# A change to a kernel

A Trainium2 kernel in raw Bass. Each change is traced through the code before it is run; then its result is given, and at the end why.

## The inputs

From the reference program:

~~~python
D_MODEL = 1024
BATCH = 1
SEQ = 256
DEPTH = 2
RMS_EPS = 1e-6
D_FF = 2816
SSD_WIDTH = D_MODEL
SSD_HEADDIM = 64
SSD_HEADS = SSD_WIDTH // SSD_HEADDIM
SSD_GROUPS = 2
SSD_HPG = SSD_HEADS // SSD_GROUPS
SSD_STATE = 128
SSD_CONV = 5
SSD_CHUNK = 128
SSD_XBC = SSD_WIDTH + 2 * SSD_GROUPS * SSD_STATE
MLA_HEADS = 8
MLA_Q_LORA = D_MODEL // 4
MLA_KV_LORA = D_MODEL // 8
MLA_NOPE = 64
MLA_ROPE = 32
MLA_QK = MLA_NOPE + MLA_ROPE
MLA_V = 64
MLA_WIDTH = MLA_HEADS * MLA_V
ROPE_BASE = 10000.0
ATTN_BLOCK = 128
CONV_WIDTH = D_MODEL // 2
CONV_GROUPS = 8
CONV_K = 3
D_MIX = SSD_WIDTH + MLA_WIDTH + CONV_WIDTH
IN_SIZES = (SSD_WIDTH, SSD_XBC, 2 * SSD_HEADS, MLA_Q_LORA, MLA_KV_LORA, MLA_ROPE, CONV_WIDTH, CONV_WIDTH, CONV_WIDTH)
D_IN = SSD_WIDTH + SSD_XBC + 2 * SSD_HEADS + MLA_Q_LORA + MLA_KV_LORA + MLA_ROPE + 3 * CONV_WIDTH
A_HEADS = 8
A_HEAD_DIM = 64
A_V_DIM = 2 * A_HEAD_DIM
A_WIDTH = A_HEADS * A_V_DIM
B_HEADS = 8
B_QK_DIM = 64
B_V_DIM = 128
CHUNK = 64
def setup_inputs(seed=0):
    out = dict(first_inputs(seed))
    for name, value in second_inputs(seed + 1).items():
        if name != "x":
            out[name + "_2"] = value
    return out
def setup_inputs(seed=0):
    import zlib
    import numpy as np
    out = dict(_drawn_inputs(seed))
    spreads = {}
    factors = {'mla_q_head_norm': 2.903,
     'norm_g_2': 7.29,
     'q_norm_g_2': 8.0,
     'k_norm_g_2': 8.0,
     'lambda_qk_2': 4.959,
     'attn_norm_g_2': 8.0,
     'conv_b_2': 31.373,
     'igate_b_2': 64.0,
     'mlstm_norm_g_2': 8.0}
    for name, (base, spread) in spreads.items():
        noise = np.random.default_rng([zlib.crc32(name.encode()), seed]).standard_normal(out[name].shape)
        drawn = base * np.exp(spread * noise) if base else spread * noise
        out[name] = __import__('jax').numpy.asarray(drawn.astype(out[name].dtype))
    for name, factor in factors.items():
        out[name] = (out[name] * factor).astype(out[name].dtype)
    return out
~~~

## The kernel

This version passes the check below. Parts that the changes do not touch are left out, as marked.

~~~python
from contextlib import ExitStack
import concourse.bass as bass
import numpy as np
from concourse import mybir
F32 = mybir.dt.float32
F32R = mybir.dt.float32r
I32 = mybir.dt.int32
ALU = mybir.AluOpType
ACT = mybir.ActivationFunctionType
AX = mybir.AxisListType
D = 1024
S = 256
# ... lines 13 to 34 left out
    at, out = 0, {}
# ... lines 36 to 43 left out
def constants():
# ... lines 45 to 49 left out
    neg = np.where(i[None, :] <= i[:, None], 0.0, -1e30).astype(np.float32)
    mk = np.concatenate([le, np.ones((128, 128), np.float32), le], 1) / np.float32(8)
# ... lines 52 to 78 left out
        for key in keys:
# ... lines 80 to 82 left out
    def up(self, name, *keys):
        return self._step(name, 1, keys)
    def landed(self, name, *keys):
        return self._step(name, 16, keys)
    def at(self, name, key):
        if self.known:
            return self.sem(name), self.value[name, key]
        return self.sem(name), 1
    def now(self, name):
        return self.sem(name), self.count.get(name, 0)
# ... lines 93 to 98 left out
    def wait_ge(self, sem, value):
        if self.met.get(id(sem), 0) < value:
            self.eng.wait_ge(sem, value)
            self.met[id(sem)] = value
# ... lines 103 to 105 left out
    def then_inc(self, sem, n):
        return self
    def wait_ge(self, sem, value):
        return self
# ... lines 110 to 114 left out
    def __init__(self, key, name, l, ks, step, c0, w, kind, src, pairs=None, after=()):
        self.key, self.name, self.l, self.c0, self.w = key, name, l, c0, w
        self.kind, self.src, self.pairs, self.after = kind, src, pairs, after
# ... lines 118 to 120 left out
WORK = {
# ... lines 122 to 128 left out
    "seg": "P78 A61 V90", "apply": "P45", "fin_y": "V148 A64", "fin_var": "V16 G147", "fin_norm": "A72",
    "conv2": "A51 V100", "cn_sq": "A106", "cn_a": "P60 A215 V176", "cn_b": "P43 V42", "cn_split": "A49 V48",
    "flip_x": "P44 A94 V96", "flip_lat": "P44 A94 V96", "flip_mo": "P44 A94 V96", "flip_ys": "P44 A94 V96",
    "flip_hb": "P44 A94 V96", "flip_oa": "P44 A94 V96", "flip_h": "P44 A60 V69", "flip_u": "P44 A60 V69",
    "evict_gate": "A128", "evict_up": "V142", "evict_down": "V137", "evict_sm": "A124", "evict_z": "A128", "evict_uq": "A107",
    "evict_ukv": "A126", "evict_xbc": "V130", "evict_ch": "V130", "evict_pr": "V130", "evict_yc": "V130",
# ... lines 135 to 144 stand in the diff
}
TABLE = {
    "decay0": "exp", "decay3": "log", "ex": "exp", "sc": "exp", "seg": "exp", "cn_a": "sqrt", "conv_silu": "silu",
    "evict_gate": "silu", "evict_z": "silu", "rope": "sin", "chain0": "exp", "chain7": "exp", "lam0": "exp", "mse": "exp",
    "as": "exp", "hconv_silu": "silu", "evict_az": "silu", "evict_bz": "silu", "evict_bo": "sigmoid", "evict_ga": "sigmoid",
# ... lines 150 to 170 left out
class Order:
# ... lines 172 to 175 left out
        self.at = {e: 0 for e in "PAVG"}
# ... lines 177 to 193 left out
        for i, st in enumerate(stages):
# ... lines 195 to 258 left out
        best, when, first = None, NEVER, NEVER
# ... lines 260 to 301 left out
        n, when = len(lin.blocks), self.at["P"]
# ... lines 303 to 337 left out
    def run(self, lins):
        while lins:
            whens = [self.start(lin) for lin in lins]
            early = min(whens)
            at = next(n for n, w in enumerate(whens) if w <= early + self.give)
            if not self.turn(whens[at]):
                assert early < NEVER, lins[at].key
                self.block(lins[at], whens[at])
                lins = [lin for lin in lins if len(lin.blocks) < len(lin.parts)]
# ... lines 347 to 363 left out
    def ffn(self, i, l, which):
# ... lines 365 to 369 left out
        for j in range(6):
# ... lines 371 to 374 left out
            up = Lin(("up", i, j), f + "w_up", l, list(range(8)), 2, c0, w, "tok", ("x", i),
                     after=before + [("evict", ("gate", i, j))])
# ... lines 377 to 383 left out
    def mix(self, i, l):
# ... lines 385 to 387 left out
        def lin(name, c0, w=512, kind="tok", more=(), after=(), pairs=None):
            if kind == "feat":
                after = [("rows", i), *after]
            return Lin((name, i, *more), "w_in", l, list(range(8)), 2, c0, w, kind, ("x", i), pairs, after)
        def rows():
# ... lines 393 to 521 left out
        lats = [Lin((name, i, n), "mla_w_" + name, l, ks, 2, c0, w, "tok", ("lat", i), pairs=[(4, 5), (6, 7), (2, 3)],
                    after=[("lat_sq", i, 1)])
# ... lines 524 to 537 left out
    def hyb(self, i, l):
        self.banks([(4, 5), (6, 7)], (0, 1, 2, 3))
        self.add("hyb_load", i)
        def lin(name, c0, n=(), kind="tok", w=512, step=2, after=()):
            if kind == "feat":
                after = [("rows", i), *after]
            return Lin((name, i, *n), "w_in_2", l, list(range(8)), step, c0, w, kind, ("x", i), after=after)
        def rows():
# ... lines 546 to 553 left out
            self.go(self.steps([[("rope2", i)]]))
# ... lines 555 to 557 left out
        def hconv(g):
# ... lines 559 to 593 left out
        def hq(j, n):
# ... lines 595 to 600 left out
            yield [("hq_rope", i, j, n)]
            yield [("hq_norm", i, j, n)]
            yield [("qkf", i, j, 4 * n + c) for c in (0, 2)]
        def diff_head(h):
            for j in range(2):
                yield "qkf", i, j, h // 2 * 2
# ... lines 607 to 612 stand in the diff
                yield "av", i, h - 2
            yield [("at", i, h)]
            if h < 6:
                self.go(diff_head(h + 2))
            yield "evict", ("va", i, h // 4)
            yield "qkf", i, 0, 6
# ... lines 619 to 637 left out
        self.run([lin("bqk", 4608, (1,), "feat")])
        for n in range(2):
            for j in range(2):
                self.run([lin("aqk", 1024 * j + 512 * n, (j, n))])
        for n in range(2):
            self.run([lin("bv", 5120 + 512 * n, (n,))])
# ... lines 644 to 650 stand in the diff
            self.run([lin("az", 3072 + 512 * n, (n,), after=[("qkf", i, 1, 4), ("qkf", i, 1, 6)])])
        for n in range(2):
            self.run([lin("ga", 8208 + 512 * n, (n,), after=[("bz_mul", i, 0), ("bz_mul", i, 1)])])
        for n in range(2):
            self.run([lin("gb", 9232 + 512 * n, (n,), after=[("hb_y", i, 0), ("hb_y", i, 1)])])
        for n in range(2):
            self.run([Lin(("wb", i, n), "w_out_b_2", l, list(range(8)), 2, 512 * n, 512, "tok", ("hb", i),
                          after=[("evict", ("gb", i, n))])])
        for n in range(2):
            self.new_x(i + 1, n)
        wa = [Lin(("wa", i, n), "w_out_a_2", l, list(range(8)), 2, 512 * n, 512, "tok", ("oa", i),
                  after=[("evict", ("ga", i, n)), ("evict", ("wb", i, n))]) for n in range(2)]
        wo = [Lin(("wo", i, n), "w_o_2", l, list(range(8)), 2, 512 * n, 512, "tok", ("u", i)) for n in range(2)]
        self.run([*wa, *wo])
class Kernel:
# ... lines 666 to 670 left out
        self.w_at, at = [], 0
        for lin, kk, _, _ in self.blocks:
            self.w_at.append(at)
            at += 128 * len(kk) * lin.w
        self.bank, self.stats, self.stat_at = {}, {}, {}
# ... lines 676 to 683 left out
    def arena(self, name, shape, at, dt=F32, base=None):
# ... lines 685 to 690 left out
    def allocate(self):
        self.top = (self.nc.sbuf_base + 31) // 32 * 32
        self.X = self.fixed("X", [128, 2, D])
        self.xn_at = self.top
# ... lines 695 to 718 left out
        self.EYER, self.TO, self.FROM = self.R[:, 0:128], self.R[:, 384:400], self.R[:, 400:416]
        self.CUT = self.R[:, 128:384].rearrange("p (d s) -> p d s", d=2)
        self.PS = [self.ctx.enter_context(self.nc.psum_tensor(f"bank{i}", [128, 512], F32)) for i in range(8)]
        mk = lambda n, s, a, dt=F32, base=None: self.arena(n, s, a, dt, base)
# ... lines 723 to 725 left out
        self.QTQ, _ = mk("QTQ", [96, 8, S], 0)
        self.QTK, _ = mk("QTK", [96, 8, S], 16384)
# ... lines 728 to 735 left out
        self.QKX, _ = mk("QKX", [128, 3104], m)
# ... lines 737 to 739 left out
        self.LN, _ = mk("LN", [128, 2, 2, 128], m)
# ... lines 741 to 747 left out
        self.RS, _ = mk("RS", [128, S], m)
# ... lines 749 to 756 left out
        self.SQ1, _ = mk("SQ1", [128, 1536], 8192)
# ... lines 758 to 761 left out
        self.ET, _ = mk("ET", [128, 4, 512], 32768)
        self.STT, x = mk("STT", [128, 2, 512], 32768)
        self.XDD, x = mk("XDD", [128, D], x)
        assert x <= xc
        self.XK, x = mk("XK", [128, 2, D], xc)
# ... lines 767 to 784 stand in the diff
        self.HTB, _ = mk("HTB", [128, 4096], h, F32R)
        self.BC, h = mk("BC", [128, 8, S], h)
        self.VB, h = mk("VB", [128, 2, 8, 130], h)
        self.GB, _ = mk("GB", [128, 2, D], h)
# ... lines 789 to 794 stand in the diff
        self.SQB, _ = mk("SQB", [128, 2, D], h)
        self.E2, h = mk("E2", [128, 3, 384], h)
        self.G2, h = mk("G2", [128, 5, S], h)
        self.SQ, _ = mk("SQ", [128, 2, D], 0, base=self.xn_at)
        self.POS, _ = mk("POS", [128, 4], 6016, I32, base=self.xn_at)
    def col(self, name, l, i=0, n=1):
        at = COL_AT[name, l] + i
        return self.COL[:, at:at + n]
    def row(self, name, l, n):
        at = ROW_AT[name, l]
# ... lines 805 to 807 left out
    def stat(self, key, n):
        kind = STAGES[key[1]][0]
        key = (kind, key[0], *key[2:])
        if key not in self.stats:
            self.stats[key] = self.stat_at.get(kind, 0)
            self.stat_at[kind] = self.stats[key] + n
            assert self.stat_at[kind] <= 288
        return self.ST[:, self.stats[key]:self.stats[key] + n]
# ... lines 816 to 820 left out
        lin, kk = self.blocks[j][:2]
# ... lines 822 to 869 left out
class PE:
    def __init__(self, k, e):
        self.k, self.e, self.w = k, e, Waits(e)
        self.up, self.at, self.now = k.sig.up, k.sig.at, k.sig.now
# ... lines 874 to 891 left out
    def tbank(self, key, name, event):
        self.nt += 1
        b = self.tset[self.nt % len(self.tset)]
        self.k.bank[key] = b
        self.bank_free(b)
        self.emptied[b] = (name, event)
        return b, self.k.PS[b]
    def tr(self, out, in_, rows=128):
        return self.e.transpose(out, in_, self.k.EYE[0:rows, 0:rows])
    def mm(self, out, lhs, rhs, start, stop):
        return self.e.matmul(out, lhs, rhs, start=start, stop=stop, skip_group_check=True)
# ... lines 903 to 906 left out
    def block(self, j):
        k, w = self.k, self.w
        lin, kk, first, last = k.blocks[j]
        _, hi, lo = k.split_of(j)
# ... lines 911 to 938 left out
        ps = self.k.PS[lin.pair[half]]
# ... lines 940 to 957 left out
    def flip(self, src, i, c0, n):
        k, w = self.k, self.w
        rows = [k.rows_of(src, c) for c in range(c0, c0 + n)]
        b, ps = self.tbank(("flip", src, i, c0), "left", (src, i, c0))
# ... lines 962 to 982 left out
    def rows(self, i):
        k, w = self.k, self.w
        dst = k.RBC if STAGES[i][0] == "mix" else k.RBC2
        b, ps = self.tbank(("rows", i), "rows_act", i)
# ... lines 987 to 993 left out
        b, ps = self.tbank(("cn", i), "cn_act", (i, "var"))
# ... lines 995 to 1001 left out
        b, ps = self.tbank(("cn", i, c), "cn_dve", (i, c))
# ... lines 1003 to 1007 left out
        b, ps = self.tbank(("qkt", i, g), "qkt_act", (i, g))
# ... lines 1009 to 1017 left out
        b, ps = self.tbank(("sc", i, h), "sc_act", (i, h))
# ... lines 1019 to 1024 left out
        b, ps = self.tbank(("pt", i, h), "pt_act", (i, h))
# ... lines 1026 to 1045 left out
        b, ps = self.tbank(("cum", i), "cum_dve", i)
# ... lines 1047 to 1057 left out
        b, ps = self.tbank(("ex", i), "ex_act", i)
# ... lines 1059 to 1066 left out
        b, ps = self.tbank(("xs", i, t, c), "xs_act", (i, t, c))
# ... lines 1068 to 1073 left out
        b, ps = self.tbank(("btk", i), "btk_act", i)
# ... lines 1075 to 1081 left out
        b, ps = self.tbank(("cbm", i), "cbm_act", i)
# ... lines 1083 to 1091 left out
        b, ps = self.tbank(("state", i, d, g), "state_act", (i, d, g))
# ... lines 1093 to 1098 left out
        b, ps = self.tbank(("fin", i, t, g), "fin_dve", (i, t, g, 0))
# ... lines 1100 to 1102 left out
    def seg(self, i, n):
        k, w = self.k, self.w
        g, t, q = n // 8, n // 4 % 2, n % 4
        b, bank = self.tbank(("seg", i, n), "et_act", (i, n))
        ps = bank[:, :].rearrange("p (d x s) -> p d x s", d=2, x=2)
# ... lines 1108 to 1133 left out
        b, ps = self.tbank(("ift", i), "if_dve", (i, "out"))
# ... lines 1135 to 1153 left out
    def qkf(self, i, j, c):
        k, w = self.k, self.w
        src = (k.QH, k.AZ)[j]
        b, ps = self.tbank(("qkf", i, j, c), "qkf_act", (i, j, c))
        for t in range(2):
            w.wait_ge(*self.at("hq_dve", (i, j, c // 4)))
        for x in range(2):
            for t in range(2):
                m = self.tr(ps[:, 256 * x + 128 * t:256 * x + 128 * t + 128], src[:, t, 128 * (c + x):128 * (c + x) + 128])
# ... lines 1163 to 1178 stand in the diff
        w.wait_ge(*self.at("chain_dve", (i, "lb")))
        w.wait_ge(*self.at("chain_act", (i, 6)))
        w.wait_ge(*self.at("const5", 0))
        self.mm(ps[:, :].rearrange("p (a s) -> p a s", a=2)[:, :, 0:128], k.EYER, k.CUT[:, 0:1, :].to_broadcast([128, 2, 128]), True, False)
        to, frm = k.TO[:, h:h + 1], k.FROM[:, h:h + 1]
        self.mm(ps[:, 0:256], to.to_broadcast([128, 128]), k.LB[:, :], False, False)
        self.mm(ps[:, 256:384], to.to_broadcast([128, 128]), k.LB[:, 128:256], False, False)
        self.mm(ps[:, 0:256], k.LB[:, 0:128], frm.to_broadcast([128, 256]), False, False)
        self.mm(ps[:, 256:384], k.LB[:, 128:256], frm.to_broadcast([128, 128]), False, True).then_inc(*self.up("mse_pe", (i, h)))
    def mn(self, i, h):
        k, w = self.k, self.w
        b, ps = self.tbank(("mn", i, h), "mn_act", (i, h))
        w.wait_ge(*self.at("ms_dve", (i, h)))
        w.wait_ge(*self.at("act_out", (("bv", i, h // 4), 1)))
        w.wait_ge(*self.at("ones_pool", i))
        for t in range(2):
            o = ps[:, 130 * t:130 * t + 129]
            for st in range(t + 1):
                at = 128 * t if st == 0 else 256
                m = self.mm(o, k.E2[:, h % 3, at:at + 128], k.VB[:, st, h, 0:129], t == 0 and st == 0, st == t)
# ... lines 1199 to 1215 stand in the diff
        w.wait_ge(*self.at("ap_dve", (i, h)))
        for x in range(3):
            m = self.tr(ps[:, 128 * x:128 * x + 128], k.PC[:, h % 2, 128 * x:128 * x + 128])
        m.then_inc(*self.up("at_pe", (i, h)))
    def av(self, i, h):
        k, w = self.k, self.w
        b, ps = self.tbank(("av", i, h), "av_act", (i, h))
        w.wait_ge(*self.at("at_act", (i, h)))
        w.wait_ge(*self.at("act_out", (("va", i, h // 4), 1)))
# ... lines 1225 to 1229 left out
class Scalar:
    def __init__(self, k, e):
        self.k, self.e, self.w = k, e, Waits(e)
        self.up, self.at, self.now = k.sig.up, k.sig.at, k.sig.now
# ... lines 1234 to 1247 left out
    def act(self, out, in_, func, **k):
        return self.e.activation(out, in_, func, **k)
# ... lines 1250 to 1258 left out
    def split(self, j):
# ... lines 1260 to 1262 left out
        raw, hi, _ = k.split_of(j)
# ... lines 1264 to 1267 left out
    def flip(self, src, i, c0, n):
        k, w = self.k, self.w
        ps = k.PS[k.bank["flip", src, i, c0]]
        hi, _ = k.left("y" if src in ("mo", "ys") else src)
# ... lines 1272 to 1278 left out
    def rows(self, i):
# ... lines 1280 to 1285 left out
    def xsq(self, i, n):
        k, w = self.k, self.w
        for t in range(2):
# ... lines 1289 to 1291 left out
            self.act(k.JUNK[:, :], k.X[:, t, 512 * n:512 * n + 512], ACT.Square,
                     accum_out=k.SS[:, at:at + 1]).then_inc(*self.up("xsq", (i, n, t)))
    def rope(self, x):
# ... lines 1295 to 1300 left out
    def evict(self, key):
        k, w = self.k, self.w
        if key[0] not in BY_ACT:
            return
        name, i = key[0], key[1]
        lin = k.lins[key]
        made = [self.at("half", key), self.at("block", lin.blocks[-1])] if name != "if" else []
        if name == "if":
            w.wait_ge(*self.at("block", lin.blocks[-1]))
            self.act(k.IFT[:, :], k.PS[lin.pair[0]][0:16, 0:256], ACT.Copy).then_inc(*self.up("act_out", (key, 0), (key, 1)))
# ... lines 1311 to 1313 left out
        for t in range(2):
# ... lines 1315 to 1334 left out
            elif name == "bv":
                n = key[2]
                m = self.act(k.VB[:, t, 4 * n:4 * n + 4, 0:128], ps.rearrange("p (h x) -> p h x", h=4), ACT.Copy, scale=r)
            elif name == "aqk":
                j, n = key[2], key[3]
                m = self.act((k.QH, k.AZ)[j][:, t, 512 * n:512 * n + 512], ps, ACT.Copy, scale=r)
# ... lines 1341 to 1347 stand in the diff
                        w.wait_ge(*self.at("bz_dve", (i, n)))
                elif name == "gb":
                    for x in range(2):
                        w.wait_ge(*self.at("hb_dve", (i, x, "y")))
                elif name == "az":
# ... lines 1353 to 1356 left out
    def conv(self, i, g, c):
# ... lines 1358 to 1360 left out
        self.act(k.XC[:, ch, :], k.XBG[:, g % 2, c, 0:256], ACT.Identity, scale=k.col("ssd_conv_w", l, ch),
                 bias=k.col("ssd_conv_b", l, ch)).then_inc(*self.up("conv_tap", (i, g, c)))
    def conv2(self, i, c):
        k, w, l = self.k, self.w, self.k.layer(i)
        w.wait_ge(*self.at("dve_out", (("pr", i), c // 2)))
        self.act(k.CW[:, c, :], k.PR[:, c, 0:256], ACT.Copy, scale=k.col("conv_w", l, c)).then_inc(*self.up("conv_tap", (i, c)))
    def conv_silu(self, i, g):
# ... lines 1368 to 1370 left out
        self.act(o, o, ACT.Silu).then_inc(*self.up("conv_act", (i, g)))
    def decay(self, i, x):
        k, w, l = self.k, self.w, self.k.layer(i)
        if x == 0:
            w.wait_ge(*self.at("decay_dve", (i, 0)))
            self.act(k.SPT[:, 1, 0:64], k.SPT[:, 0, 0:64], ACT.Exp, scale=-1.0).then_inc(*self.up("decay_act", (i, 0)))
            self.act(k.SPT[:, 5, 0:32], k.row("ssd_a_log", l, 32), ACT.Exp).then_inc(*self.up("decay_act", (i, 1)))
# ... lines 1378 to 1381 left out
    def lat_sq(self, i, t):
        k, w = self.k, self.w
        w.wait_ge(*self.at("act_out", (("sm", i), t)))
        sq = k.QK[:, t, :, :].rearrange("p a b -> p (a b)")
        self.act(sq[:, 0:256], k.SM[:, t, 32:288], ACT.Square, accum_out=k.stat(("latq", i, t), 1)).then_inc(
            *self.up("lat_act", (i, t, 0)))
        self.act(sq[:, 288:416], k.SM[:, t, 288:416], ACT.Square, accum_out=k.stat(("latk", i, t), 1)).then_inc(
# ... lines 1389 to 1408 left out
    def cn_split(self, i, c):
        k, w = self.k, self.w
        hi, _ = k.left("y")
# ... lines 1412 to 1416 left out
        for key in ((("uq", i, 0), t), (("uq", i, 1), t), (("ukv", i, 0), t), (("ukv", i, 1), t)):
# ... lines 1418 to 1420 left out
    def qkt(self, i, g):
# ... lines 1422 to 1425 left out
        scale = k.col("mla_k_head_norm", k.layer(i))[0:96, :] if g >= 8 else 1.0
        self.act(o, k.PS[k.bank["qkt", i, g]][0:96, :], ACT.Copy, scale=scale).then_inc(*self.up("qkt_act", (i, g)))
    def sc(self, i, h):
        k, w = self.k, self.w
        mx, sums, scale = k.stat(("scm", i, h), 2), k.stat(("scs", i), 16), k.stat(("scq", i), 16)
# ... lines 1431 to 1433 left out
        for t in range(2):
            m = self.act(k.MP[:, h % 2, t, :], k.PS[k.bank["sc", i, h]][:, 256 * t:256 * t + 256], ACT.Exp, bias=mx[:, t:t + 1],
                         scale=scale[:, 8 * t + h:8 * t + h + 1], accum_out=sums[:, 8 * t + h:8 * t + h + 1])
# ... lines 1437 to 1449 left out
        ps = k.PS[k.bank["cum", i]]
# ... lines 1451 to 1455 left out
    def ex(self, i):
        k, w = self.k, self.w
        w.wait_ge(*self.at("ex_pe", i))
        self.act(k.EX[:, :], k.PS[k.bank["ex", i]][:, 0:128], ACT.Exp).then_inc(*self.up("ex_act", i))
    def xs(self, i, t, c):
        k, w = self.k, self.w
        w.wait_ge(*self.at("xs_pe", (i, t, c)))
        self.act(k.XS[:, t, 128 * c:128 * c + 512], k.PS[k.bank["xs", i, t, c]][:, :], ACT.Copy).then_inc(
            *self.up("xs_act", (i, t, c)))
    def btk(self, i):
        k, w = self.k, self.w
        w.wait_ge(*self.at("btk_pe", i))
        self.act(k.BTK[:, :, :].rearrange("p t n -> p (t n)"), k.PS[k.bank["btk", i]][:, :], ACT.Copy).then_inc(
            *self.up("btk_act", i))
    def cbm(self, i):
        k, w = self.k, self.w
        w.wait_ge(*self.at("cbm_pe", i))
        self.act(k.CB[:, :, :, :].rearrange("p t g s -> p (t g s)"), k.PS[k.bank["cbm", i]][:, :], ACT.Copy).then_inc(
            *self.up("cbm_act", i))
    def state(self, i, d, g):
# ... lines 1476 to 1479 left out
        self.act(k.STT[:, g, :], k.PS[k.bank["state", i, d, g]][:, :], ACT.Copy).then_inc(*self.up("state_act", (i, d, g)))
    def seg(self, i, n):
# ... lines 1482 to 1487 left out
        self.act(k.ET[:, n % 4, :], k.PS[k.bank["seg", i, n]][:, :], ACT.Exp).then_inc(*self.up("et_act", (i, n)))
    def fin_y(self, i, t, g):
        k, w = self.k, self.w
        xs, st = k.XS[:, t, 512 * g:512 * g + 512], k.stat(("fin", i, t, g), 1)
        w.wait_ge(*self.at("fin_dve", (i, t, g, 2)))
        self.act(k.YT[:, t, 512 * g:512 * g + 512], xs, ACT.Square, accum_out=st).then_inc(*self.up("fin_act", (i, t, g)))
    def fin_norm(self, i, t, g):
        k, w = self.k, self.w
        xs, st = k.XS[:, t, 512 * g:512 * g + 512], k.stat(("fin", i, t, g), 1)
        w.wait_ge(*self.at("rsqrt_pool", ("fin", i, t, g)))
        self.act(xs, xs, ACT.Copy, scale=st).then_inc(*self.up("fin_act", (i, t, g, "y")))
    def hconv(self, i, c):
        k, w, l = self.k, self.w, self.k.layer(i)
        w.wait_ge(*self.at("dve_out", (("bqk", i, c // 4), c % 4 // 2)))
        self.act(k.BC[:, c, :], k.BX[:, c, 0:256], ACT.Identity, scale=k.col("conv_w_2", l, c),
                 bias=k.col("conv_b_2", l, c)).then_inc(*self.up("conv_tap", (i, "h", c)))
    def hconv_silu(self, i, x):
# ... lines 1505 to 1511 stand in the diff
            w.wait_ge(*self.at("chain_dve", (i, 0)))
            self.act(k.SP2[:, 1, :], k.SP2[:, 0, :], ACT.Exp, scale=-1.0).then_inc(*self.up("chain_act", (i, 0)))
        elif x == 6:
            w.wait_ge(*self.at("chain_dve", (i, "mt")))
            self.act(k.LB[:, :], k.G2[:, 3, :], ACT.Copy).then_inc(*self.up("chain_act", (i, 6)))
        elif x == 7:
            w.wait_ge(*self.at("chain_pe", (i, 7)))
            self.act(k.EM[:, :, :], k.PS[k.bank["chain", i, 7]][:, 0:128].rearrange("p (t h) -> p t h", t=2)[:, :, 0:8],
                     ACT.Exp, scale=-1.0).then_inc(*self.up("em_act", i))
    def lam(self, i, x):
        k, w = self.k, self.w
        if x == 0:
            lam = k.stat(("lam", i), 4)
            w.wait_ge(*self.at("lam_dve", (i, 0)))
            self.act(lam[:, 0:2], lam[:, 0:2], ACT.Exp).then_inc(*self.up("lam_act", i))
    def hq_sq(self, i, j, n):
# ... lines 1528 to 1530 left out
        if j:
            w.wait_ge(*self.at("hq_dve", (i, 0, n)))
        self.act(k.SQ[:, n, :].rearrange("p (t x) -> p t x", t=2), (k.QH, k.AZ)[j][:, :, 512 * n:512 * n + 512], ACT.Square).then_inc(
            *self.up("hq_act", (i, j, n)))
# ... lines 1535 to 1542 stand in the diff
        if h >= 3:
            w.wait_ge(*self.at("mn_pe", (i, h - 3)))
        self.act(k.E2[:, h % 3, :], k.PS[k.bank["mse", i, h]][:, 0:384], ACT.Exp).then_inc(*self.up("ms_act", (i, h)))
    def mn(self, i, h):
        k, w = self.k, self.w
        w.wait_ge(*self.at("mn_pe", (i, h)))
        self.act(k.HB[:, :, h, 0:129], k.PS[k.bank["mn", i, h]][:, 0:260].rearrange("p (t x) -> p t x", t=2)[:, :, 0:129],
                 ACT.Copy).then_inc(*self.up("mn_act", (i, h)))
# ... lines 1551 to 1557 left out
    def as_(self, i, h):
        k, w = self.k, self.w
        mx, sm = k.stat(("asn", i, h), 4), k.stat(("ass", i), 32)
        g = 2 * (h % 4)
        scq = k.stat(("scq", i, h // 4), 16)
# ... lines 1563 to 1574 stand in the diff
        if h >= 2:
            w.wait_ge(*self.at("av_pe", (i, h - 2)))
        self.act(k.PT2[:, h % 2, :], k.PS[k.bank["at", i, h]][:, 0:384], ACT.Copy).then_inc(*self.up("at_act", (i, h)))
    def av(self, i, h):
# ... lines 1579 to 1581 left out
        self.act(k.QH[:, :, 128 * h:128 * h + 128], k.PS[k.bank["av", i, h]][:, 0:256].rearrange("p (t x) -> p t x", t=2), ACT.Copy).then_inc(
# ... lines 1583 to 1590 left out
class Vector:
    def __init__(self, k, e):
        self.k, self.e, self.w = k, e, Waits(e)
        self.up, self.at, self.now = k.sig.up, k.sig.at, k.sig.now
# ... lines 1595 to 1631 left out
        ps = k.PS[k.bank["flip", src, i, c0]]
# ... lines 1633 to 1657 left out
    def rope(self, x):
# ... lines 1659 to 1697 left out
        lin = k.lins[key]
# ... lines 1699 to 1718 left out
        elif name in ("wb", "wa"):
# ... lines 1720 to 1868 left out
        st = k.stat(("qk", i, t), 16)
# ... lines 1870 to 1875 left out
        st = k.stat(("qk", i, t), 16)
# ... lines 1877 to 1880 left out
        e.tensor_scalar(k.stat(("scq", i), 16)[:, 8 * t:8 * t + 8], st[:, 0:8], 96 ** -0.5, None, ALU.mult).then_inc(
            *self.up("scq_dve", (i, t)))
# ... lines 1883 to 1892 left out
    def qk_rope(self, i, t):
        k, w, e = self.k, self.w, self.e
        x1, x2 = (k.QK[:, t, :, at:at + 16].rearrange("p (j h) x -> p j h x", j=2) for at in (64, 80))
        c1, s2, s1, c2 = (k.T1[:, a, t, :, :].unsqueeze(2).to_broadcast([128, 2, 8, 16]) for a in range(4))
# ... lines 1897 to 1906 left out
    def sc(self, i, h):
        k, w, e = self.k, self.w, self.e
        mx = k.stat(("scm", i, h), 2)
# ... lines 1910 to 1912 left out
        scale = k.stat(("scq", i), 16).rearrange("p (t h) -> p t h", t=2)[:, :, h]
# ... lines 1914 to 1926 left out
        st = k.stat(("mo", i, t), 8)
# ... lines 1928 to 1939 left out
        ps = k.PS[k.bank["cum", i]]
# ... lines 1941 to 1945 left out
        at = 64 * d + 32 * d + 16
# ... lines 1947 to 1958 left out
        at = 64 * t + 32 * (1 - t)
# ... lines 1960 to 1967 left out
        both = k.ET[:, n % 4, 0:256]
# ... lines 1969 to 1991 left out
        st = self.k.stat(("fin", i, t, g), 1)
        w.wait_ge(*self.at("fin_act", (i, t, g)))
        e.tensor_scalar(st, st, 1.0 / 512, EPS, ALU.mult, ALU.add).then_inc(*self.up("var_dve", ("fin", i, t, g)))
    def hconv(self, i, c):
# ... lines 1996 to 2003 left out
    def ift(self, i):
        k, w, e, l = self.k, self.w, self.e, self.k.layer(i)
        IF, SP = k.IF, k.SP2
# ... lines 2007 to 2019 left out
    def chain(self, i, x):
        k, w, e = self.k, self.w, self.e
        SP, IF, G2 = k.SP2, k.IF, k.G2
        up, now = self.up, self.now
# ... lines 2024 to 2036 left out
        elif x == 4:
            ps = k.PS[k.bank["chain", i, 4]]
            w.wait_ge(*self.at("chain_pe", (i, 4)))
            w.wait_ge(*self.at("ones_pool", i))
# ... lines 2041 to 2053 left out
                *up("chain_dve", (i, "lb")))
    def lam(self, i, x):
        k, w, e, l = self.k, self.w, self.e, self.k.layer(i)
# ... lines 2057 to 2063 stand in the diff
            w.wait_ge(*self.now("lam_dve"))
            e.tensor_reduce(lam[:, 0:2], tmp.rearrange("p (a b) -> p a b", a=2), AX.X, ALU.add).then_inc(*self.up("lam_dve", (i, 0)))
        else:
# ... lines 2067 to 2070 left out
    def rope2(self, i):
# ... lines 2072 to 2083 left out
    def hq_sum(self, i, j, n):
        k, w, e = self.k, self.w, self.e
        st = k.stat(("hq", i, j, n), 16)
        w.wait_ge(*self.at("hq_act", (i, j, n)))
        e.tensor_reduce(st, k.SQ[:, n, :].rearrange("p (n w) -> p n w", n=16), AX.X, ALU.add).then_inc(*self.up("hq_dve"))
        w.wait_ge(*self.now("hq_dve"))
        e.tensor_scalar(st, st, 1.0 / 64, EPS, ALU.mult, ALU.add).then_inc(*self.up("var_dve", ("hq", i, j, n)))
    def hq_rope(self, i, j, n):
        k, w, e = self.k, self.w, self.e
        x = (k.QH, k.AZ)[j][:, :, 512 * n:512 * n + 512].rearrange("p t (g w) -> p t g w", w=64)
        tmp = k.SQ[:, n, :].rearrange("p (t g w) -> p t g w", t=2, w=64)
# ... lines 2095 to 2101 left out
        m.then_inc(*self.up("hq_dve"))
        w.wait_ge(*self.now("hq_dve"))
        for t in range(2):
            m = e.tensor_tensor(x[:, t, :, :], x[:, t, :, :], cos[:, t, :, :], ALU.mult)
        m.then_inc(*self.up("hq_dve"))
        w.wait_ge(*self.now("hq_dve"))
        e.tensor_tensor(x, x, tmp, ALU.add).then_inc(*self.up("hq_dve", (i, j, n, "rope")))
    def hq_norm(self, i, j, n):
        k, w, e = self.k, self.w, self.e
        st = k.stat(("hq", i, j, n), 16)
        w.wait_ge(*self.at("rsqrt_pool", ("hq", i, j, n)))
        if j:
            x = k.AZ[:, :, 512 * n:512 * n + 512].rearrange("p t (g w) -> p t g w", w=64)
            w.wait_ge(*self.at("hq_dve", (i, j, n, "rope")))
            e.tensor_tensor(x, x, st.rearrange("p (t g) -> p t g", t=2).unsqueeze(3).to_broadcast([128, 2, 8, 64]),
                            ALU.mult).then_inc(*self.up("hq_dve", (i, j, n)))
        else:
            e.tensor_scalar(k.stat(("scq", i, n), 16), st, 0.125, None, ALU.mult).then_inc(*self.up("hq_dve", (i, j, n)))
# ... lines 2120 to 2128 stand in the diff
        up, now = self.up, self.now
        w.wait_ge(*self.at("mn_act", (i, 7)))
        w.wait_ge(*self.at("em_act", i))
# ... lines 2132 to 2136 left out
    def hb_sum(self, i, t):
        k, w, e = self.k, self.w, self.e
        st, ed = k.stat(("hbn", i, t), 8), k.stat(("dene", i), 16)[:, 8 * t:8 * t + 8]
        w.wait_ge(*self.at("hb_act", (i, t)))
        e.tensor_reduce(st, k.SQB[:, t, :].rearrange("p (h x) -> p h x", h=8), AX.X, ALU.add).then_inc(*self.up("hb_dve", (i, t, "sum")))
        w.wait_ge(*self.now("hb_dve"))
        e.scalar_tensor_tensor(st, st, 1.0 / 128, ed, ALU.mult, ALU.add).then_inc(*self.up("var_dve", ("hbn", i, t)))
    def hb_norm(self, i, t):
# ... lines 2145 to 2147 left out
        e.tensor_tensor(hh, hh, k.stat(("hbn", i, t), 8).unsqueeze(2).to_broadcast([128, 8, 128]), ALU.mult).then_inc(
# ... lines 2149 to 2156 left out
    def bz_mul(self, i, n):
        k, w, e = self.k, self.w, self.e
        for name in ("bo", "bz"):
            for t in range(2):
                w.wait_ge(*self.at("act_out", ((name, i, n), t)))
        o = k.BO[:, :, 512 * n:512 * n + 512]
# ... lines 2163 to 2181 stand in the diff
        PA, PC = k.PA[:, h % 2, :, :], k.PC[:, h % 2, :]
        f = k.stat(("apf", i, h), 2)
        for r in range(2):
            w.wait_ge(*self.at("as_act", (i, h, r)))
# ... lines 2186 to 2192 left out
        for t, c0, c1 in ((0, 0, 128), (1, 128, 384)):
            m = e.scalar_tensor_tensor(PC[:, c0:c1], PA[:, 1, c0:c1], f[:, t:t + 1], PA[:, 0, c0:c1], ALU.mult, ALU.add)
        m.then_inc(*self.up("ap_dve", (i, h)))
    def oan_var(self, i, g):
        k, w, e = self.k, self.w, self.e
        st, es = (k.stat((name, i, g), 8) for name in ("oan", "oane"))
        s0 = k.stat(("ass", i), 32)[:, 16 * g:16 * g + 16].rearrange("p (h t r) -> p t h r", h=4, t=2)[:, :, :, 0]
        as3 = lambda a: a.rearrange("p (t n) -> p t n", t=2)
        for r in range(2):
            w.wait_ge(*self.at("as_act", (i, 4 * g + 3, r)))
# ... lines 2203 to 2209 left out
    def oan_y(self, i, g):
# ... lines 2211 to 2214 left out
        st = k.stat(("oan", i, g), 8).rearrange("p (t n) -> p t n", t=2)
        w.wait_ge(*self.at("rsqrt_pool", ("oan", i, g)))
        e.tensor_tensor(o4, o4, st.unsqueeze(3).to_broadcast([128, 2, 4, 128]), ALU.mult).then_inc(*self.up("oan_dve"))
# ... lines 2218 to 2222 left out
class Pool:
    def __init__(self, k, e):
        self.k, self.e, self.w = k, e, Waits(e)
        self.up, self.at, self.now = k.sig.up, k.sig.at, k.sig.now
# ... lines 2227 to 2255 left out
        st = k.stat(key, n)
# ... lines 2257 to 2276 left out
    def kpe(self, i):
        k, w = self.k, self.w
        for t in range(2):
            w.wait_ge(*self.at("act_out", (("sm", i), t)))
            w.wait_ge(*self.at("lat_act", (i, t)))
            self.e.tensor_copy(k.QK[:, t, 8:16, 64:96], k.SM[:, t, 416:448].unsqueeze(1).to_broadcast([128, 8, 32])).then_inc(
# ... lines 2283 to 2285 left out
        st = k.stat(("qk", i, t), 16)
# ... lines 2287 to 2291 left out
    def skip(self, i, t):
# ... lines 2293 to 2297 left out
        self.e.tensor_tensor(h16(k.XK[:, t, :]), h16(k.XS[:, t, :]),
                             k.row("ssd_d", k.layer(i), 16).unsqueeze(2).to_broadcast([128, 16, 64]), ALU.mult).then_inc(
            *self.up("skip_pool", (i, t)))
    def fin_var(self, i, t, g):
        self.rsqrt(("fin", i, t, g), 1)
# ... lines 2303 to 2308 stand in the diff
        e.memset(k.G2[:, 4, :], 0.0).then_inc(*self.up("ones_pool", i))
    def hq_sum(self, i, j, n):
# ... lines 2311 to 2315 left out
class Sync:
    def __init__(self, k, e):
        self.k, self.e, self.w = k, e, Waits(e)
        self.up, self.at, self.now = k.sig.up, k.sig.at, k.sig.now
    def program(self):
        k, w, e = self.k, self.w, self.e
        for n in range(2):
            for t in range(2):
                e.dma_start(k.X[:, t, 512 * n:512 * n + 512], k.io["x"][0, 128 * t:128 * t + 128, 512 * n:512 * n + 512]).then_inc(
                    *k.sig.landed(f"x_in{n}{t}", 0))
        for j, (lin, kk, _, _) in enumerate(k.blocks):
# ... lines 2327 to 2331 left out
        for n in range(2):
            for t in range(2):
                w.wait_ge(*k.x_added(LAST, n, t))
                e.dma_start(k.io["out"][0, 128 * t:128 * t + 128, 512 * n:512 * n + 512], k.X[:, t, 512 * n:512 * n + 512]).then_inc(
# ... lines 2336 to 2347 left out
        for engine in (PE, Scalar, Vector, Pool, Sync):
# ... lines 2349 to 2356 left out
def pack_small(inputs):
# ... lines 2358 to 2362 left out
    rows = []
# ... lines 2364 to 2374 left out
    for lin, kk, _, _ in blocks:
# ... lines 2376 to 2393 left out
~~~

## The check

Each version is built for the chip and then run in the instruction-level simulator with its race detector on. The run must end, and the outputs must be finite and agree with the reference within bounds. A version can fail by a data race, a semaphore race, a deadlock, NaN or inf, wrong values, a read of memory that it has not written, or a refusal by the build. The simulator fills memory that was never written with NaN and refuses most reads of bytes that still belong to an earlier tile.

## Change 1, to the kernel above

~~~diff
--- before.py
+++ after.py
@@ -135,10 +135,10 @@
     "evict_wout": "V137",
     "evict_if": "A40", "ift": "P20 V108", "chain0": "V20 A24", "chain1": "V112", "chain2": "V188", "chain3": "V43",
     "chain4": "P45 V116", "chain5": "V138", "chain6": "A42 V87", "chain7": "P25 A30", "lam0": "V70 A22", "lam1": "V30",
-    "hconv": "A59 V152", "hconv_silu": "A105", "rope2": "V120", "hq_sq": "A105", "hq_sum": "V140 G380", "hq_rope": "V405",
-    "hq_norm": "V123", "qkf": "P45 A60", "msc": "P124", "mse": "P62 A50 V57", "mn": "P68 A40",
+    "hconv": "A59 V152", "hconv_silu": "A160", "rope2": "V120", "hq_sq": "A105", "hq_sum": "V140 G380", "hq_rope": "V405",
+    "hq_norm": "V123", "qkf": "P45 A88", "msc": "P74", "mse": "P62 A50 V65", "mn": "P68 A40",
     "hb_den": "V62", "hb_sq": "A105", "hb_sum": "V142 G166", "hb_norm": "V123", "hb_y": "V123",
-    "as": "P147 V143 A202", "ap": "V125", "at": "P34 A50", "av": "P68 A40",
+    "as": "P100 V125 A202", "ap": "V125", "at": "P34 A50", "av": "P68 A40",
     "oan_sq": "A105", "oan_var": "V157 G242", "oan_y": "V285", "bz_mul": "V124",
     "evict_bv": "A137", "evict_aqk": "A137", "evict_va": "A137", "evict_bo": "A137", "evict_az": "A137", "evict_bz": "A137",
     "evict_ga": "A137", "evict_gb": "A137", "evict_bqk": "V137", "evict_wb": "V137", "evict_wa": "V274", "evict_wo": "V137",
@@ -607,6 +607,7 @@
             if h < 2:
                 yield "mn", i, 7
                 yield "lam", i, 1
+                yield "hq_rope", i, 1, 1
             yield [("as", i, h)]
             yield [("ap", i, h)]
             if h >= 2:
@@ -644,7 +645,7 @@
         for n in range(2):
             self.run([lin("va", 2048 + 512 * n, (n,), after=[("hconv", i, 7)])])
         for n in range(2):
-            self.run([lin("bo", 6160 + 512 * n, (n,))])
+            self.run([lin("bo", 6160 + 512 * n, (n,), after=[("mse", i, 7)])])
         for n in range(2):
             self.run([lin("bz", 7184 + 512 * n, (n,))])
         for n in range(2):
@@ -767,18 +768,19 @@
         self.CB, x = mk("CB", [128, 2, 2, 128], x)
         assert x <= xc + 10240
         self.YT, _ = mk("YT", [128, 2, D], 0, base=self.xn_at)
-        self.QT2, h = mk("QT2", [128, 16, S], 0)
-        self.PA, h = mk("PA", [128, 2, 2, 384], h)
+        self.QT2, h = mk("QT2", [128, 8, S], 0)
+        self.KT2, h = mk("KT2", [128, 8, 2, S], h)
+        self.T2, _ = mk("T2", [128, 2, 2, 2, 64], h)
+        self.IF, _ = mk("IFG", [128, 2, 2, 128], h)
         self.PC, h = mk("PC", [128, 2, 384], h)
         self.RBC2, x = mk("RBC2", [128, 2, S], h)
         self.IFT, _ = mk("IFT", [16, S], x)
         self.PT2, h = mk("PT2", [128, 2, 384], h)
-        self.T2, _ = mk("T2", [128, 2, 2, 2, 64], h)
-        self.IF, h = mk("IFG", [128, 2, 2, 128], h)
         self.LB, h = mk("LB", [128, S], h, F32R)
         self.SP2, h = mk("SP2", [128, 8, 16], h)
         self.EM, h = mk("EM", [128, 2, 8], h)
         assert h <= 32768
+        self.PA, _ = mk("PA", [128, 2, 2, 384], 0, base=self.xn_at)
         h = 32768
         self.VA, _ = mk("VA", [128, 2, D], h)
         self.BX, h = mk("BX", [128, 8, 260], h)
@@ -789,6 +791,7 @@
         self.HB, h = mk("HB", [128, 2, 8, 130], h)
         self.QH, h = mk("QH", [128, 2, D], h)
         self.AZ, h = mk("AZ", [128, 2, D], h)
+        self.QZ, _ = mk("QZ", [128, 4, 2, S], h)
         self.BO, h = mk("BO", [128, 2, D], h)
         self.GA, _ = mk("GA", [128, 2, D], h)
         self.BZ, h = mk("BZ", [128, 2, D], h)
@@ -1163,16 +1166,13 @@
         m.then_inc(*self.up("qkf_pe", (i, j, c)))
     def msc(self, i, p):
         k, w = self.k, self.w
-        ps = [self.tbank(("msc", i, 2 * p + x), "ms_dve", (i, 2 * p + x))[1] for x in range(2)]
         for x in range(2):
             w.wait_ge(*self.at("hconv_act", (i, x)))
-        for st, (at, t0, wd) in enumerate(((0, 0, 256), (256, 128, 128))):
-            for x in range(2):
-                rows = slice(64 * x, 64 * x + 64)
-                m = self.mm(ps[x][:, at:at + wd], k.BC[rows, 4 + p, 128 * st:128 * st + 128], k.BC[rows, p, t0:t0 + wd],
-                            st == 0, st == 1)
-                if st:
-                    m.then_inc(*self.up("msc_pe", (i, 2 * p + x)))
+        for st in range(2):
+            b, ps = self.tbank(("msc", i, p, st), "ms_dve", (i, 2 * p + 1))
+            wd = 256 - 128 * st
+            self.mm(ps[:, 0:2 * wd].rearrange("p (x s) -> p x s", x=2), k.BC[:, 4 + p, 128 * st:128 * st + 128],
+                    k.QZ[:, p, :, 128 * st:256], True, True).then_inc(*self.up("msc_pe", (i, p, st)))
     def mse(self, i, h):
         k, w = self.k, self.w
         b, ps = self.tbank(("mse", i, h), "ms_act", (i, h))
@@ -1199,17 +1199,16 @@
         m.then_inc(*self.up("mn_pe", (i, h)))
     def as_(self, i, h):
         k, w = self.k, self.w
-        ps = [self.tbank(("as", i, h, r), "as_act", (i, h, r))[1] for r in range(2)]
         for j in range(2):
             w.wait_ge(*self.at("qkf_act", (i, j, h // 2 * 2)))
         w.wait_ge(*self.at("const5", 0))
-        for c0, c1, q0, k1 in ((0, 128, 0, 128), (128, 384, 128, 256)):
-            for r in range(2):
-                rr = slice(64 * r, 64 * r + 64)
-                self.mm(ps[r][:, c0:c1], k.QT2[rr, h, q0:q0 + 128], k.QT2[rr, 8 + h, 0:k1], c0 == 0, False)
-        for r in range(2):
-            self.mm(ps[r][:, :].rearrange("p (a s) -> p a s", a=2)[:, :, 0:128], k.EYER, k.CUT[:, 1:2, :].to_broadcast([128, 2, 128]),
-                    False, True).then_inc(*self.up("as_pe", (i, h, r)))
+        for t in range(2):
+            b, bank = self.tbank(("as", i, h, t), "as_act", (i, h, t))
+            wd = 128 + 128 * t
+            ps = bank[:, 0:2 * wd].rearrange("p (r s) -> p r s", r=2)
+            self.mm(ps, k.QT2[:, h, 128 * t:128 * t + 128], k.KT2[:, h, :, 0:wd], True, False)
+            self.mm(ps[:, :, wd - 128:wd], k.EYER, k.CUT[:, 1:2, :].to_broadcast([128, 2, 128]), False, True).then_inc(
+                *self.up("as_pe", (i, h, t)))
     def at_(self, i, h):
         k, w = self.k, self.w
         b, ps = self.tbank(("at", i, h), "at_act", (i, h))
@@ -1341,7 +1340,9 @@
             else:
                 dst = {"va": k.VA, "bo": k.BO, "bz": k.BZ, "ga": k.GA, "az": k.AZ, "gb": k.GB}[name]
                 func = {"va": ACT.Copy, "az": ACT.Silu, "bz": ACT.Silu}.get(name, ACT.Sigmoid)
-                if name == "va":
+                if name == "bo":
+                    w.wait_ge(*self.at("msc_pe", (i, 3, 1)))
+                elif name == "va":
                     w.wait_ge(*self.at("hconv_dve", (i, 7)))
                 elif name == "ga":
                     for n in range(2):
@@ -1505,7 +1506,14 @@
         k, w = self.k, self.w
         w.wait_ge(*self.at("hconv_dve", (i, 4 * x + 3)))
         o = k.BC[:, 4 * x:4 * x + 4, :]
-        self.act(o, o, ACT.Silu).then_inc(*self.up("hconv_act", (i, x)))
+        if x:
+            self.act(o, o, ACT.Silu).then_inc(*self.up("hconv_act", (i, x)))
+            return
+        w.wait_ge(*self.at("ones_pool", i))
+        for r in range(2):
+            rows = slice(64 * r, 64 * r + 64)
+            m = self.act(k.QZ[rows, :, r, :], o[rows, :, :], ACT.Silu)
+        m.then_inc(*self.up("hconv_act", (i, x)))
     def chain(self, i, x):
         k, w = self.k, self.w
         if x == 0:
@@ -1535,8 +1543,15 @@
     def qkf(self, i, j, c):
         k, w = self.k, self.w
         w.wait_ge(*self.at("qkf_pe", (i, j, c)))
-        self.act(k.QT2[:, 8 * j + c:8 * j + c + 2, :].rearrange("p a s -> p (a s)"), k.PS[k.bank["qkf", i, j, c]][:, :],
-                 ACT.Copy).then_inc(*self.up("qkf_act", (i, j, c)))
+        ps = k.PS[k.bank["qkf", i, j, c]]
+        if j == 0:
+            self.act(k.QT2[:, c:c + 2, :].rearrange("p a s -> p (a s)"), ps[:, :], ACT.Copy).then_inc(*self.up("qkf_act", (i, j, c)))
+            return
+        w.wait_ge(*self.at("ones_pool", i))
+        for r in range(2):
+            rows = slice(64 * r, 64 * r + 64)
+            m = self.act(k.KT2[rows, c:c + 2, r, :], ps[rows, :].rearrange("p (a s) -> p a s", a=2), ACT.Copy)
+        m.then_inc(*self.up("qkf_act", (i, j, c)))
     def mse(self, i, h):
         k, w = self.k, self.w
         w.wait_ge(*self.at("mse_pe", (i, h)))
@@ -1563,12 +1578,14 @@
         w.wait_ge(*self.at("as_dve", (i, h)))
         if h >= 2:
             w.wait_ge(*self.at("ap_dve", (i, h - 2)))
-        for r in range(2):
-            for t, c0, c1 in ((0, 0, 128), (1, 128, 384)):
-                at = 4 * h + 2 * t + r
-                m = self.act(k.PA[:, h % 2, r, c0:c1], k.PS[k.bank["as", i, h, r]][:, c0:c1], ACT.Exp, bias=mx[:, 2 * r + t:2 * r + t + 1],
-                             scale=scq[:, 8 * t + g + r:8 * t + g + r + 1], accum_out=sm[:, at:at + 1])
-            m.then_inc(*self.up("as_act", (i, h, r)))
+        w.wait_ge(*self.at("hq_dve", (i, 1, 1, "rope")))
+        for t, c0, wd in ((0, 0, 128), (1, 128, 256)):
+            for r in range(2):
+                at = 2 * t + r
+                m = self.act(k.PA[:, h % 2, r, c0:c0 + wd], k.PS[k.bank["as", i, h, t]][:, wd * r:wd * r + wd], ACT.Exp,
+                             bias=mx[:, at:at + 1], scale=scq[:, 8 * t + g + r:8 * t + g + r + 1],
+                             accum_out=sm[:, 4 * h + at:4 * h + at + 1])
+            m.then_inc(*self.up("as_act", (i, h, t)))
     def at_(self, i, h):
         k, w = self.k, self.w
         w.wait_ge(*self.at("at_pe", (i, h)))
@@ -2057,7 +2074,7 @@
         lam_init = 0.8 - 0.6 * float(np.exp(-0.3 * l))
         lam, lq = k.stat(("lam", i), 4), k.row("lambda_qk_2", l, 256)
         if x == 0:
-            tmp = k.PA[:, 0, 0, 0:128]
+            tmp = k.QT2[:, 0, 0:128]
             w.wait_ge(*self.at("ones_pool", i))
             e.tensor_tensor(tmp[:, 0:64], lq[:, 0:64], lq[:, 64:128], ALU.mult)
             e.tensor_tensor(tmp[:, 64:128], lq[:, 128:192], lq[:, 192:256], ALU.mult).then_inc(*self.up("lam_dve"))
@@ -2120,9 +2137,12 @@
     def mse(self, i, h):
         k, w, e = self.k, self.w, self.e
         e_ = k.E2[:, h % 3, :]
-        w.wait_ge(*self.at("msc_pe", (i, h)))
         w.wait_ge(*self.at("ms_act", (i, h)))
-        e.tensor_tensor(e_, e_, k.PS[k.bank["msc", i, h]][:, 0:384], ALU.mult).then_inc(*self.up("ms_dve", (i, h)))
+        for st, c0, wd in ((0, 0, 256), (1, 256, 128)):
+            w.wait_ge(*self.at("msc_pe", (i, h // 2, st)))
+            ps = k.PS[k.bank["msc", i, h // 2, st]][:, wd * (h % 2):wd * (h % 2) + wd]
+            m = e.tensor_tensor(e_[:, c0:c0 + wd], e_[:, c0:c0 + wd], ps, ALU.mult)
+        m.then_inc(*self.up("ms_dve", (i, h)))
     def hb_den(self, i):
         k, w, e = self.k, self.w, self.e
         den, ed = (k.stat((name, i), 16).rearrange("p (t h) -> p t h", t=2) for name in ("den", "dene"))
@@ -2163,19 +2183,15 @@
         e.tensor_tensor(o, o, k.BZ[:, :, 512 * n:512 * n + 512], ALU.mult).then_inc(*self.up("bz_dve", (i, n)))
     def as_(self, i, h):
         k, w, e = self.k, self.w, self.e
-        mx, neg = k.stat(("asm", i, h % 2), 6), k.stat(("asn", i, h), 4)
-        m3 = mx.rearrange("p (r k) -> p r k", r=2)
-        scq = k.stat(("scq", i, h // 4), 16).rearrange("p (t g) -> p g t", t=2)[:, 2 * (h % 4):2 * (h % 4) + 2, :]
-        for r in range(2):
-            w.wait_ge(*self.at("as_pe", (i, h, r)))
-            e.tensor_reduce(mx[:, 3 * r:3 * r + 3], k.PS[k.bank["as", i, h, r]][:, 0:384].rearrange("p (r k) -> p r k", r=3), AX.X,
-                            ALU.max).then_inc(*self.up("as_dve"))
-        w.wait_ge(*self.now("as_dve"))
-        e.tensor_tensor(m3[:, :, 1], m3[:, :, 1], m3[:, :, 2], ALU.max).then_inc(*self.up("as_dve"))
+        mx, neg = (k.stat(key, 4).rearrange("p (t r) -> p t r", t=2) for key in (("asm", i, h % 2), ("asn", i, h)))
+        scq = k.stat(("scq", i, h // 4), 16).rearrange("p (t g) -> p t g", t=2)[:, :, 2 * (h % 4):2 * (h % 4) + 2]
+        for t in range(2):
+            w.wait_ge(*self.at("as_pe", (i, h, t)))
+            ps = k.PS[k.bank["as", i, h, t]][:, 0:256 + 256 * t].rearrange("p (r s) -> p r s", r=2)
+            e.tensor_reduce(mx[:, t, :], ps, AX.X, ALU.max).then_inc(*self.up("as_dve"))
         w.wait_ge(*self.now("as_dve"))
         w.wait_ge(*self.at("hq_dve", (i, 0, h // 4)))
-        e.scalar_tensor_tensor(neg.rearrange("p (r t) -> p r t", r=2), m3[:, :, 0:2], -1.0, scq, ALU.mult, ALU.mult).then_inc(
-            *self.up("as_dve", (i, h)))
+        e.scalar_tensor_tensor(neg, mx, -1.0, scq, ALU.mult, ALU.mult).then_inc(*self.up("as_dve", (i, h)))
     def ap(self, i, h):
         k, w, e, l = self.k, self.w, self.e, self.k.layer(i)
         s2 = k.stat(("ass", i), 32)[:, 4 * h:4 * h + 4].rearrange("p (t r) -> p t r", t=2)
@@ -2303,6 +2319,8 @@
     def hyb_load(self, i):
         k, w, e = self.k, self.w, self.e
         w.wait_ge(*self.at("block", k.last_block(k.order.tails[i - 1], i - 1, 1)))
+        e.memset(k.QZ[:, :, :, :], 0.0)
+        e.memset(k.KT2[:, :, :, :], 0.0)
         e.memset(k.VB[:, :, :, 128:130], 1.0)
         e.memset(k.BX[:, :, 0:3], 0.0)
         e.memset(k.IF[:, :, :, :], 0.0)
~~~

### Trace

1. The hunks in order.
- `WORK`: new costs, which change the issue order only.
- `diff_head`: heads 0 and 1 also need `hq_rope` (i,1,1).
- The eviction of `bo` is placed after `("mse", i, 7)`.
- Arena: `QT2` halves, `KT2` is new, `T2` and `IF` move onto `PC`'s offset, `PA` moves to `xn_at`.
- `QZ` [128,4,2,256] shares `BO`'s offset.
- PE `msc`: one bank per `st`, key `msc_pe` (i,p,st), moving operand `QZ`.
- PE `as_`: one bank per `t`, moving operand `KT2`.
- ACT `evict`: `bo` waits on `msc_pe` (i,3,1).
- ACT `hconv_silu` x=0 writes `QZ`; ACT `qkf` j=1 writes `KT2`.
- ACT `as_`: new wait on the last rope, loop order t then r.
- DVE `lam`: `tmp` moves to `QT2`.
- DVE `mse` and `as_`: new bank keys and slices.
- Pool `hyb_load`: memsets of `QZ` and `KT2`.

2. Arena bytes. `QT2` 0..8192, `KT2` 8192..24576, `PC` 24576..27648, `PT2` 27648..30720, `LB` to 31744, `SP2` to 32256, `EM` to 32320. `assert h <= 32768` holds. `RBC2` takes 27648..29696 and `IFT` 29696..30720, both under `PT2` as before. `T2` is 2048 bytes, `IF` 2048, inside `PC`'s 3072. `QZ` is 4·2·256·4 = 8192 bytes, exactly `BO`. `PA` is 6144 bytes inside `SQ`'s 8192.

3. `T2`/`IF` under `PC`. Before, they had bytes of their own. The first `PC` write is DVE `ap`, after `as_act` (0,·). That follows the wait on `hq_dve` (i,1,1,"rope"). Each rope step counts on the DVE semaphore `hq_dve`; head 0 needs ropes (0,0), (1,0), (1,1). Does rope (0,1) come before? ACT `hq_sq` has `if j: w.wait_ge(*self.at("hq_dve", (i, 0, n)))`, so (1,1) follows the norm of (0,1), which follows its rope. All `T2` reads are covered. `IF` feeds the chain, and `yield "mn", i, 7` puts head 0 after the chain steps that `mse` waits for, through `mn_pe`. The `ift` and `chain` lines that last read `IF` are left out.

4. `PA` over `SQ`. ACT `as_` writes `PA[:, h%2]`, bytes 0..3072 or 3072..6144, across both `SQ` halves. The last DVE user of `SQ[:,1]` is `e.tensor_tensor(x, x, tmp, ALU.add)` keyed (i,1,1,"rope"), and `as_` now waits on it. `SQ[:,0]`'s last user is rope (1,0), before `qkf_pe` (1,0) and so before `as_pe` of head 0. `hq_sum` reads precede their ropes in the yields.

5. `lam` temp in `QT2[:, 0, 0:128]`. DVE writes and reduces it after `ones_pool`. ACT `qkf` (0,0) writes the same bytes after `qkf_pe`, which waits `hq_dve` (i,0,0). If `lam` 0 sits earlier on DVE than that norm, with `now("hq_dve")` waits between, the chain closes it; its place in the order is in lines left out. `yield "lam", i, 1` is needed only at heads 0 and 1, so a late `lam` 0 is a possible overlap, not a shown one.

6. Memsets. `QZ` and `KT2` memsets carry no increment; the last memset, `e.memset(k.G2[:, 4, :], 0.0).then_inc(*self.up("ones_pool", i))`, does. Each Q7 core keeps its own 16 partitions and its queue is strict FIFO, and every memset spans all 128 partitions, so each core ends the earlier ones first. Both ACT writers wait on `ones_pool` before writing. The off-diagonal halves are zero when PE reads them, through `hconv_act` and `qkf_act`. `KT2` covers 16384..24576, old `PA`/`PC` ground, and `QZ` old `BO` ground; the memsets sit behind the `block` wait at the head of `hyb_load`, the same wait that guards `VB`, `BX`. Whether earlier-stage readers of those particular bytes have finished by that block rests on lines left out.

7. `msc` values. `QZ[0:64, p, 0, :]` holds head 2p, `QZ[64:128, p, 1, :]` head 2p+1. For st=0: wd 256, output 512 columns, one bank; rhs `QZ[:, p, :, 0:256]`. For st=1: wd 128, 256 columns, keys 128..255 against queries 128..255. Zeros remove the other head from the contraction. DVE `mse` for h=3: p=1, st 0 slice 256:512 onto `e_[0:256]`, st 1 slice 128:256 onto `e_[256:384]`. This equals the old layout. `BC[0:4]` now stays un-activated; the only printed reader of its activated values was `msc`.

8. `msc` banks. Both are released by `ms_dve` (i,2p+1), the later of the two readers on DVE. `tset` has four banks. Sequence for p: msc st0, msc st1, mse 2p, mse 2p+1 takes four banks. A bank request that wraps onto an `msc` bank before `mse` 2p+1 is issued on PE would deadlock. Before, the second bank had the same release, the first an earlier one. If `mn` 2p or a `qkf` were issued between `mse` 2p and 2p+1, the rotation gives b0,b1 msc, b2 mse, b3 other, and `mse` 2p+1 lands on b0, waiting on its own result. The `msc`/`mse` generator and `bank_free` are in lines left out, so this stays open.

9. `bo` over `QZ`. ACT evict waits on `msc_pe` (i,3,1). The Trainium skill, "TensorE: Matmul & The Clock Gate", states matmuls end in program order, so all `QZ` reads are done if p=3 is last; `after=[("mse", i, 7)]` places the eviction late enough. The memset precedes through `hconv_act`.

10. PE `as_`. t=0: wd 128, out 256 columns as [r,128], mask on all of it. t=1: wd 256, out 512 columns, mask on `ps[:, :, 128:256]`, columns 128:256 and 384:512. The first matmul has start and writes every column, so the mask accumulates. Each bank holds one group. The mask matmul's dtypes are unchanged. `KT2[rows, c:c+2, r, :]` takes `ps[rows]` on the same partitions. Key `qkf_act` (i,j,h//2*2) covers head h.

11. DVE and ACT `as_`. `mx[:, t, :]` reduces [r, wd]; `neg` is laid out (t r), and ACT reads `mx[:, 2t+r]`, consistent. `scq` as [t, g] matches `8*t+g+r`. Sums keep index `4h+2t+r`. DVE reads a bank before `as_dve` (i,h), ACT after it, and PE reuses it after `as_act` (i,h,t). `ap` and `oan_var` wait on keys 0 and 1, which both exist and together cover all four activations. `asm` shrinks from 6 to 4, reused at h+2 behind head h+1's `now("as_dve")` wait.

12. Weighing. No printed line shows a certain fault: shapes, masks, keys and space agree. Possible faults, in order: a bank wrap in `msc` (step 8), a late `lam` 0 on `QT2` (step 5), earlier readers under the new memsets (step 6). All depend on unprinted lines. The riskiest new access is ACT's write of `PA` over `SQ`, closed by `w.wait_ge(*self.at("hq_dve", (i, 1, 1, "rope")))`. The forecast is a pass.

Verdict before the run: it passes the check (chance of passing: 62 in 100).

### Result

The version passed the check.

## Why change 1 passed

A near version failed with a data race:

~~~text
RaceCondition: Serialization hazard (Pool instruction with Q7 core 0 writing SBUF partitions 64-79 then Pool instruction with Q7 core 4 writing SBUF partitions 64-79): the earlier instruction is Pool instruction #69 and engine Pool is only synchronized with Pool instructions through #66 when the current instruction issues; two Q7 cores both reading, or both writing, the same 16 SBUF partitions at the same time can corrupt data and hang the Pool engine (seen on trn2 hardware). Make the Pool engine wait for the earlier instruction's completion before it issues the current one.
Earlier instruction:
[cut]
~~~

From that version to this one:

~~~diff
--- before.py
+++ after.py
@@ -2320,8 +2320,6 @@
         k, w, e = self.k, self.w, self.e
         w.wait_ge(*self.at("block", k.last_block(k.order.tails[i - 1], i - 1, 1)))
-        e.memset(k.QZ[64:128, :, 0, :], 0.0)
-        e.memset(k.QZ[0:64, :, 1, :], 0.0)
-        e.memset(k.KT2[64:128, :, 0, :], 0.0)
-        e.memset(k.KT2[0:64, :, 1, :], 0.0)
+        e.memset(k.QZ[:, :, :, :], 0.0)
+        e.memset(k.KT2[:, :, :, :], 0.0)
         e.memset(k.VB[:, :, :, 128:130], 1.0)
         e.memset(k.BX[:, :, 0:3], 0.0)
~~~

The weakest place was the zeroing of `QZ` and `KT2` in Pool `hyb_load`, where memsets follow each other without a wait.

The near version cleared only the off-diagonal halves, alternating `k.QZ[64:128, :, 0, :]` and `k.QZ[0:64, :, 1, :]`, likewise `KT2`. The deciding rule comes from the message and the counting of Q7 cores from the operand's start partition. With start 64, core 0 writes partitions 64-79; with start 0 over 128 partitions, core 4 does. Two cores writing the same 16 partitions need a wait or an explicit drain between the instructions, whether or not the bytes overlap. The message names #69 and sync through #66, not the lines. The earlier one is likely a `64:128` memset, the later likely `e.memset(k.VB[:, :, :, 128:130], 1.0)`, since the `0:64` memsets never reach 64-79. The hazard is real on trn2.

Here `e.memset(k.QZ[:, :, :, :], 0.0)` and `e.memset(k.KT2[:, :, :, :], 0.0)` start at partition 0 like `VB`, `BX`, `IF` and `G2`, so each partition keeps one core. That shared start also protected the older memsets. Full clearing overlaps the diagonal halves ACT writes, and `w.wait_ge(*self.at("ones_pool", i))` in `hconv_silu` and `qkf` orders that. On the chip: not run.

The trace in hindsight. Step 6 held the deciding reason: "every memset spans all 128 partitions", so each partition stays with one Q7 core. It used this only for completion order and did not name the two-core hazard of a memset starting at partition 64; step 12 ranked `PA` over `SQ` as riskiest. One statement is false: step 6 gives `KT2` as 16384..24576, while it covers 8192..24576, as step 2 has it. Its lower half is old `QT2` ground, and only its upper half is old `PA`/`PC` ground. Steps 3, 5, 6 and 8 rested on left-out lines (`IF` readers, the place of `lam` 0, earlier readers under the memsets, `bank_free`). The run settles these for the simulator: no bank-wrap deadlock in `msc`, no race on `QT2` or under the new memsets.

To carry over. When a change adds back-to-back GpSimd memsets or compute instructions on partition slices, compare their start partitions: if two of them cover the same 16 partitions from different starts, different Q7 cores write those partitions, and a wait on the earlier instruction's completion is needed even for disjoint bytes.
